# A change to a kernel

A Trainium2 kernel in Tile. Each change is traced through the code before it is run; then its result is given, and at the end why.

## The inputs

From the reference program:

~~~python
D_MODEL = 1024
BATCH = 1
SEQ = 256
DEPTH = 2
GRID_W = 64
CTX_LEN = 256
CHUNK = 128
A_GROUP_DIM = 128
A_GROUPS = D_MODEL // A_GROUP_DIM
D_A = A_GROUPS * A_GROUP_DIM
R_HEADS = 4
R_QK_DIM = D_MODEL // 8
R_V_DIM = D_MODEL // 4
D_RQK = R_HEADS * R_QK_DIM
D_RV = R_HEADS * R_V_DIM
D_IN = 2 * D_A + 2 * D_RQK + 2 * D_RV + 2 * D_MODEL
KV_START = 2 * D_A + D_RQK
KV_END = KV_START + D_RQK + D_RV
ROPE_BASE = 10000.0
MOE_GROUPS = 4
EXPERTS_PER_GROUP = 8
N_EXPERTS = MOE_GROUPS * EXPERTS_PER_GROUP
TOP_K = 2
EXPERT_FF = D_MODEL // 2
MOE_BLOCK = 128
EPS = 1e-6
kernel_name = 'hybrid_sgu_retention_hmoe_dit'
_drawn_inputs = setup_inputs
def setup_inputs(seed: int = 0) -> dict:
    key = jax.random.key(seed)
    ks = jax.random.split(key, 24)
    f32 = jnp.float32
    d = D_MODEL
    def nrm(k, shape, s):
        return jax.random.normal(k, shape, f32) * s
    base_logit = jnp.log(2.0 ** (5.0 + jnp.arange(R_HEADS, dtype=f32)) - 1.0)
    return {
        'x': nrm(ks[0], (BATCH, SEQ, d), 1.0),
        'c': nrm(ks[1], (BATCH, d), 1.0),
        'ctx': nrm(ks[2], (BATCH, CTX_LEN, d), 1.0),
        'c_ctx': nrm(ks[3], (d,), 1.0),
        'w_ada': nrm(ks[4], (DEPTH, d, 6 * d), 0.5 * d ** -0.5),
        'b_ada': nrm(ks[5], (DEPTH, 6 * d), 0.02),
        'g_mix': 1.0 + nrm(ks[6], (DEPTH, d), 0.02),
        'g_ffn': 1.0 + nrm(ks[7], (DEPTH, d), 0.02),
        'w_in': nrm(ks[8], (DEPTH, d, D_IN), d ** -0.5),
        'w_s': nrm(ks[9], (DEPTH, A_GROUPS, CHUNK, CHUNK), CHUNK ** -0.5),
        'b_s': 1.0 + nrm(ks[10], (DEPTH, A_GROUPS, CHUNK), 0.02),
        'g_sgu': 1.0 + nrm(ks[11], (DEPTH, D_A), 0.02),
        'decay_logit': base_logit + nrm(ks[12], (DEPTH, 2, R_HEADS), 0.1),
        'w_pa': nrm(ks[13], (DEPTH, D_A, d), D_A ** -0.5),
        'w_pb': nrm(ks[14], (DEPTH, D_RV, d), D_RV ** -0.5),
        'w_out': nrm(ks[15], (DEPTH, d, d), d ** -0.5),
        'w_group': nrm(ks[16], (DEPTH, d, MOE_GROUPS), d ** -0.5),
        'b_group': nrm(ks[17], (DEPTH, MOE_GROUPS), 0.01),
        'w_erouter': nrm(ks[18], (DEPTH, d, N_EXPERTS), d ** -0.5),
        'b_erouter': nrm(ks[19], (DEPTH, N_EXPERTS), 0.01),
        'w1': nrm(ks[20], (DEPTH, N_EXPERTS, d, EXPERT_FF), d ** -0.5),
        'w3': nrm(ks[21], (DEPTH, N_EXPERTS, d, EXPERT_FF), d ** -0.5),
        'w2': nrm(ks[22], (DEPTH, N_EXPERTS, EXPERT_FF, d), EXPERT_FF ** -0.5),
        'g_final': 1.0 + nrm(ks[23], (d,), 0.02),
    }
def setup_inputs(seed=0):
    import zlib
    import numpy as np
    out = dict(_drawn_inputs(seed))
    spreads = {}
    factors = {'g_mix': 4.774,
     'g_ffn': 3.173,
     'b_s': 5.356,
     'g_sgu': 8.0,
     'b_group': 8.0,
     'b_erouter': 6.847,
     'g_final': 2.905}
    for name, (base, spread) in spreads.items():
        noise = np.random.default_rng([zlib.crc32(name.encode()), seed]).standard_normal(out[name].shape)
        drawn = base * np.exp(spread * noise) if base else spread * noise
        out[name] = jnp.asarray(drawn.astype(out[name].dtype))
    for name, factor in factors.items():
        out[name] = (out[name] * factor).astype(out[name].dtype)
    return out
~~~

## The kernel

This version passes the check below. Parts that the changes do not touch are left out, as marked.

~~~python
import math
from contextlib import ExitStack
import numpy as np
import concourse.bass as bass
import concourse.tile as tile
from concourse import mybir
from concourse.masks import make_identity
from concourse._compat import with_exitstack
F32 = mybir.dt.float32
F32R = mybir.dt.float32r
BF16 = mybir.dt.bfloat16
I32 = mybir.dt.int32
# ... lines 13 to 17 left out
P = 128
D = 1024
KD = D // P
NX = 256
NTOK = 512
# ... lines 23 to 26 left out
EXPERTS = 32
# ... lines 28 to 30 left out
CAP = 64
NBLK = EXPERTS + 16
EPS = 1e-6
U0, VA0, Q0, K0, V0, GR0, GA0, GB0 = 0, 1024, 2048, 2560, 3072, 4096, 5120, 6144
LOW = -3.0e38
PRE = (({29: 1, 52: 1, 55: 1, 57: 1, 60: 1, 62: 2, 64: 1, 68: 2, 76: 1}, 5, 9),
       ({4: 1, 8: 2, 12: 1, 18: 1, 33: 1, 38: 1, 47: 1, 50: 2, 58: 1, 59: 1, 60: 1, 61: 1, 63: 1, 65: 1, 73: 1, 74: 1, 75: 1}, 2, 12))
HEAD = 3
RING = (25, 35)
KEPT = [dict(zip((*range(a, a + 5), *range(b, b + 4)), ("raw", "raw", "raw") + 3 * ("whi", "wlo"))) for a, b in ((12, 19), (24, 29))]
@with_exitstack
def hybrid_kernel(
    ctx: ExitStack,
    tc: tile.TileContext,
    x_d, c_d, ctx_d, cctx_d, w_ada, b_ada, g_mix, g_ffn, w_in, w_s, b_s, g_sgu, decay,
    w_pa, w_pb, w_out, w_group, b_group, w_erouter, b_erouter, w1, w3, w2, g_final, rot_d, out_d,
    dump=None,
):
    nc = tc.nc
    depth = w_in.shape[0]
    V, S, G, T = nc.vector, nc.scalar, nc.gpsimd, nc.tensor
    const = ctx.enter_context(tc.tile_pool(name="const", bufs=1))
    u4 = ctx.enter_context(tc.tile_pool(name="u4", bufs=33))
    wp = ctx.enter_context(tc.tile_pool(name="wp", bufs=3))
    a4 = ctx.enter_context(tc.tile_pool(name="a4", bufs=4))
    t2 = ctx.enter_context(tc.tile_pool(name="t2", bufs=7))
    sm = ctx.enter_context(tc.tile_pool(name="sm", bufs=1))
    ps = ctx.enter_context(tc.tile_pool(name="ps", bufs=8, space=PSUM))
    dr = ctx.enter_context(tc.tile_pool(name="dr", bufs=1, space=DRAM))
    ctx.enter_context(tc.manual_schedule(engines={mybir.EngineType.PE, mybir.EngineType.SP}))
    cnt = [0]
    def nm(s):
        cnt[0] += 1
        return f"{s}_{cnt[0]}"
    def bank():
        return ps.tile([P, 512], F32, tag="mm", name=nm("mm"))
    def t2t(shape=(P, 512), dt=F32):
        return t2.tile(list(shape), dt, tag="t2", name=nm("t2"))
    def a4t(shape=(P, D), dt=F32):
        return a4.tile(list(shape), dt, tag="a4", name=nm("a4"))
    def u4t(shape=(P, D), dt=F32):
        return u4.tile(list(shape), dt, tag="u4", name=nm("u4"))
    def small(shape, dt=F32, tag=None, bufs=2):
        return sm.tile(list(shape), dt, tag=tag, name=nm(tag), bufs=bufs)
    def after(inst, gate):
        if gate is not None:
# ... lines 77 to 81 left out
    for t in range(4):
        xt = u4t()
        src = x_d[0, t * P:(t + 1) * P] if t < 2 else ctx_d[0, (t - 2) * P:(t - 1) * P]
        nc.sync.dma_start(xt, src)
        xs.append(xt)
        if t == 0:
            nc.sync.dma_start(crow[0:KD], c_d.rearrange("o (k p) -> (o k) p", p=P))
        elif t == 1:
# ... lines 90 to 95 left out
    G.iota(iota, pattern=[[1, P]], base=0, channel_multiplier=0, allow_small_or_imprecise_dtypes=True)
    after_p = t2t((P, P))
    G.iota(after_p, pattern=[[1, P]], base=0, channel_multiplier=-1, allow_small_or_imprecise_dtypes=True)
    upper = const.tile([P, P], BF16, name="upper")
    V.tensor_scalar(out=upper, in0=after_p, scalar1=0.0, scalar2=None, op0=ALU.is_gt)
# ... lines 101 to 111 left out
    start.enter_context(tc.manual_schedule(engines=ENG3))
    S.activation(first_silu, mhalf, AF.Silu)
    cst = const.tile([P, KD, 2], F32, name="cst")
    cst32 = u4t((P, KD, 32))
    V.memset(cst32, 0.0)
    gcol = const.tile([P, 4, KD], F32, name="gcol")
    biases = [t2t((P, 256)) for _ in range(2)]
    for b in biases:
        G.memset(b, 0.0)
    def rows_turned():
        S.activation(crow, crow, AF.Silu)
        tp = bank()
        T.transpose(tp[:, 0:2 * KD], crow, ident[0:2 * KD, 0:2 * KD])
        V.tensor_copy(cst32[:, :, 0:2], tp[:, 0:2 * KD].rearrange("p (i k) -> p k i", i=2))
        V.tensor_copy(cst, cst32[:, :, 0:2])
        tp = bank()
        T.transpose(tp[:, 0:4 * KD], grow, ident[0:4 * KD, 0:4 * KD])
# ... lines 129 to 135 left out
        V.tensor_scalar(out=ax, in0=dec, scalar1=-1.0, scalar2=None, op0=ALU.mult)
        V.tensor_tensor(out=ax, in0=ax, in1=dec, op=ALU.min)
        S.activation(yy, ax, AF.Exp)
        V.tensor_scalar(out=ax, in0=yy, scalar1=2.0, scalar2=None, op0=ALU.add)
        V.reciprocal(ax, ax)
        V.tensor_tensor(out=yy, in0=yy, in1=ax, op=ALU.mult)
        V.tensor_tensor(out=ax, in0=yy, in1=yy, op=ALU.mult)
# ... lines 143 to 146 left out
        V.tensor_tensor(out=acc, in0=acc, in1=yy, op=ALU.mult)
        V.tensor_scalar(out=ax, in0=dec, scalar1=0.0, scalar2=None, op0=ALU.min)
        V.scalar_tensor_tensor(out=lgf, in0=acc, scalar=-2.0, in1=ax, op0=ALU.mult, op1=ALU.add)
        V.tensor_scalar(out=lgs[:, 0], in0=lg[:, :, 1], scalar1=-1.0, scalar2=None, op0=ALU.mult)
        V.tensor_scalar(out=lgs[:, 1], in0=lg[:, :, 0], scalar1=float(NX), scalar2=None, op0=ALU.mult)
        V.tensor_scalar(out=lgs[:, 2], in0=lg[:, :, 1], scalar1=float(NX), scalar2=None, op0=ALU.mult)
# ... lines 153 to 156 left out
        V.tensor_scalar(out=ss, in0=ss, scalar1=1.0 / D, scalar2=EPS, op0=ALU.mult, op1=ALU.add)
# ... lines 158 to 163 left out
        S.activation(junk, xt, AF.Square, accum_out=ss)
        return rms_of(ss)
    low_by = [V]
    def split_w(raw, shape=(P, 4, 256), view=None):
        hi = wp.tile(list(shape), F32R, tag="whi", name=nm("whi"))
        lo = wp.tile(list(shape), F32R, tag="wlo", name=nm("wlo"))
        rv = raw if view is None else view
        S.activation(hi, rv, AF.Copy)
# ... lines 172 to 183 left out
    def defer(n, fn):
        deferred.append((ticks[0] + n, fn))
# ... lines 186 to 200 left out
    def mm3(out, sh, sl, mh, ml, first, last):
        T.matmul(out, lhsT=sh, rhs=mh, start=first, stop=False)
        T.matmul(out, lhsT=sh, rhs=ml, start=False, stop=False)
        return T.matmul(out, lhsT=sl, rhs=mh, start=False, stop=last)
    coming, ready, taken, layer, units = [], [], [0], [0], []
    def pump(n):
        l = layer[0]
        for _ in range(n):
            j = len(units)
            if j == EXPERTS * 12:
                return
            e, i = divmod(j, 12)
            c = i % 4
            jr = (j if j < 8 else j - 3) % RING[l]
            if 8 <= j < 11:
                tl = a4t((P, 2, 512))
            elif jr in KEPT[l] and j < EXPERTS * 12 - 12:
                tag = KEPT[l][jr]
                tl = wp.tile([P, 2, 512], F32, tag=tag, name=nm(tag))
            else:
                tl = u4t((P, 2, 512))
            if i < 8:
                src = (w1, w3)[i % 2][l, e].rearrange("(a p j) f -> p a j f", p=P, j=2)[:, i // 2]
            else:
                src = w2[l, e].rearrange("(s p) n -> p s n", p=P)[:, c]
                tl = tl.rearrange("p a b -> p (a b)")
            nc.sync.dma_start(tl, src)
            units.append(tl)
    def fill(n):
        while len(ready) < n and coming:
            ready.append(coming.pop(0)())
    def take():
        fill(3)
        taken[0] += 1
        pump(PRE[layer[0]][0].get(taken[0] - 1, 0))
        return ready.pop(0)
    def feat_major(jobs):
        os_ = [bank() for _ in jobs]
# ... lines 239 to 256 left out
    def tok_major(jobs):
        os_ = [bank()[:, 0:256] for _ in jobs]
# ... lines 259 to 262 left out
    def split_act(dst_hi, dst_lo, src, eng=None):
        S.activation(dst_hi, src, AF.Copy)
# ... lines 265 to 271 left out
    def ada_raw(l, v, k, alloc=u4t):
# ... lines 273 to 282 left out
    def ada_first(c):
        o = bank()
        units_ = []
        def load():
            k = len(units_)
            raw = u4t((P, 2, HALF))
            nc.sync.dma_start(raw, w_ada[0, k * P:(k + 1) * P, 0:2 * D].rearrange("p (v n) -> p v n", v=2)[:, :, c * HALF:(c + 1) * HALF])
            units_.append(raw)
        def step(k):
            for v in range(2):
                for j in range(2):
                    g = 32 * (2 * v + j)
                    T.matmul(o[g:g + 32, 0:256], lhsT=cst32[:, k, :], rhs=units_[k][:, v, j * 256:(j + 1) * 256], start=(k == 0),
                             stop=(k == KD - 1), tile_position=(0, g))
        def finish(b):
            r = t2t((P, 256))
            V.tensor_tensor(out=r, in0=o[:, 0:256], in1=b, op=ALU.add)
            o2 = bank()
            for c_ in range(2):
                T.transpose(o2[:, c_ * P:(c_ + 1) * P], r[:, c_ * P:(c_ + 1) * P], ident)
# ... lines 303 to 312 left out
    def ada_steps(l, v):
        streams = 1 if l == depth - 1 and v > 1 else 2
        acc = []
        def step(k):
            raw = raws.pop(0)
            if nexts:
                raws.append(ada_raw(*nexts.pop(0), u4t if ticks[0] < 30 else a4t))
            for i in range(streams):
                if k == 0:
                    acc.append((u4t if ticks[0] < 24 else a4t)((P, 4, 256)))
                if k == 0 and i:
                    S.activation(acc[i], raw, AF.Copy, scale=cst[:, k, i:i + 1])
                elif k == 0:
                    V.tensor_scalar(out=acc[i], in0=raw, scalar1=cst[:, k, i:i + 1], scalar2=None, op0=ALU.mult)
                elif i == 0:
                    V.scalar_tensor_tensor(out=acc[i], in0=raw, scalar=cst[:, k, i:i + 1], in1=acc[i], op0=ALU.mult, op1=ALU.add)
                else:
                    S.activation(raw, raw, AF.Copy, scale=cst[:, k, i:i + 1])
# ... lines 331 to 334 left out
        def finish(b):
            o = bank()
            for i in range(streams):
                for j in range(4):
                    T.matmul(o[32 * j:32 * j + 32, i * 256:(i + 1) * 256], lhsT=ones32, rhs=acc[i][:, j], start=True, stop=True,
# ... lines 340 to 354 left out
        def columns(r):
            o2 = bank()
            for i in range(streams):
                for c_ in range(2):
                    T.transpose(o2[:, (2 * i + c_) * P:(2 * i + c_ + 1) * P], r[:, i, c_ * P:(c_ + 1) * P], ident)
# ... lines 360 to 376 left out
    def router_const(l):
        for i in range(1 if l == depth - 1 else 2):
            o = bank()
            for k in range(KD):
                T.matmul(o[:, 0:36], lhsT=mods[l][:, i, 2, k:k + 1].to_broadcast([P, P]), rhs=wr[:, k], start=(k == 0), stop=(k == KD - 1))
# ... lines 382 to 387 left out
        nc.sync.dma_start(wr[:, :, 0:32], w_erouter[l].rearrange("(k p) n -> p k n", p=P))
        for i in range(2):
            nc.sync.dma_start(rc[:, i, 32:36], b_group[l].partition_broadcast(P))
            nc.sync.dma_start(rc[:, i, 0:32], b_erouter[l].partition_broadcast(P))
    def row_everywhere(tl):
        for hh in range(2):
            o = bank()
            T.matmul(o, lhsT=ones32[0:1, 0:1].to_broadcast([1, P]), rhs=tl[0:1, hh * 512:(hh + 1) * 512], start=True, stop=True)
            S.activation(tl[:, hh * 512:(hh + 1) * 512], o, AF.Copy)
    def load_gating(l):
        wsT = u4t((P, 8, P))
        wsr = u4t((P, 8, P))
        bsb = u4t((P, 8, P))
        nc.sync.dma_start(wsr, w_s[l].rearrange("g p q -> p g q"))
        nc.sync.dma_start(bsb, b_s[l].rearrange("g p -> (g p)").partition_broadcast(P).rearrange("q (g p) -> q g p", g=8))
        def turn():
            for hh in range(2):
                o = bank()
                for g in range(4):
                    T.transpose(o[:, g * P:(g + 1) * P], wsr[:, hh * 4 + g], ident)
                V.tensor_copy(wsT[:, hh * 4:hh * 4 + 4], o.rearrange("p (g q) -> p g q", g=4))
        return wsT, bsb, turn
    ms = {}
    def mod_slices(l, pc):
        r = []
        for i in range(1 if l == depth - 1 else 2):
            tl = t2t((P, 2, 256))
            nc.sync.dma_start(tl, ada_d[l][i].rearrange("(v n) -> v n", v=6)[2:5:2, pc * 256:(pc + 1) * 256].partition_broadcast(P))
            r.append(tl)
# ... lines 417 to 422 left out
    def plan(l):
# ... lines 424 to 426 left out
        for kh, src, cols in ([(kh, w_in, VA0 + pc * 256) for pc, kh in va_order]
                              + [(kh, w_in, U0 + pc * 256) for pc in range(4) for kh in range(2)]
                              + [(kh, w, c0 + pc * 256) for pc in range(4) for w, c0 in ((w_in, GA0), (w_pa, 0)) for kh in range(2)]):
            coming.append(lambda kh=kh, src=src, cols=cols: piece(src[l], cols, kh))
# ... lines 431 to 437 left out
    for l in range(depth):
# ... lines 439 to 441 left out
        nt = 2 if last else 4
# ... lines 443 to 445 left out
        def normed(ts):
            r = []
            for t in ts:
# ... lines 449 to 451 left out
                r.append(xx)
            return r
        def turned_in(xx):
            xi = [u4t((P, 4, NX)) for _ in range(2)]
            for tt in range(2):
                for hh in range(2):
                    o = bank()
                    for k in range(4):
                        T.transpose(o[:, k * P:(k + 1) * P], xx[tt][:, (hh * 4 + k) * P:(hh * 4 + k + 1) * P], ident)
                    dst = xi[hh][:, :, tt * P:(tt + 1) * P]
                    if hh:
                        S.activation(dst, o.rearrange("p (k n) -> p k n", k=4), AF.Copy)
# ... lines 464 to 471 left out
        def turned_bank(xx, o, kp, tt):
            for k in range(2):
                T.transpose(o[:, k * NX + tt * P:k * NX + (tt + 1) * P], xx[tt][:, (2 * kp + k) * P:(2 * kp + k + 1) * P], ident)
        def modulated_bank(i, o, tl, dst, kp, ways):
            for step in range(3):
                for k, w in ((2 * kp, ways[0]), (2 * kp + 1, ways[1])):
# ... lines 478 to 481 left out
                    elif step == 0:
                        V.tensor_scalar(out=h, in0=src, scalar1=sc, scalar2=sh, op0=ALU.mult, op1=ALU.add)
                    elif step == 1 and w[1] == "S":
                        S.activation(hi, h, AF.Copy)
                    elif step == 1:
# ... lines 487 to 489 left out
        if not last:
# ... lines 491 to 502 left out
            for k in range(KD):
                hk = u4t((P, 2, NTOK), F32R)
                hx.append((hk[:, 0], hk[:, 1]))
# ... lines 506 to 508 left out
            todo_ = list(range(KD))
# ... lines 510 to 529 left out
            for pc in range(HEAD):
                b2 = [bank() for _ in range(nt // 2)]
                tok_half([(hx, t * P) for t in range(nt)], [b2[t // 2][:, t % 2 * 256:(t % 2 + 1) * 256] for t in range(nt)], 0, True, next_step)
                part = u4t((P, 4, 256))
                for t2_ in range(2):
                    S.activation(part[:, 2 * t2_:2 * t2_ + 2], b2[t2_].rearrange("p (t n) -> p t n", t=2), AF.Copy)
                first.append(part)
            start.close()
            raws.append(ada_raw(*nexts.pop(0)))
# ... lines 539 to 543 left out
        else:
            def pairs():
                r = []
                for k in range(KD):
                    if k % 2 == 0:
                        hk = u4t((P, 2, 2, NX), F32R)
                    r.append((hk[:, k % 2, 0], hk[:, k % 2, 1]))
                return r
            hx, hc, xc = pairs(), pairs(), []
            os_ = [bank() for _ in range(KD // 2)]
# ... lines 554 to 556 left out
            for kp in range(KD // 2):
                if kp % 2 == 0:
                    tl = u4t((P, 4, NX))
# ... lines 560 to 565 left out
            def ctx_part(kp):
                if kp % 2 == 0:
                    xc.append(u4t((P, 4, NX)))
                o = bank()
# ... lines 570 to 576 left out
            def ada_rest():
                ada_planned([(1, v) for v in range(2, 6)])
                raws.append(ada_raw(*nexts.pop(0), a4t))
# ... lines 580 to 587 left out
        wsT, bsb = gating[0:2]
        va = [u4t() for _ in range(nt)]
        lo = small([P, 4, 40], tag="lo", bufs=1)
        stats = lo.rearrange("p a b -> p (a b)")[:, 0:96].rearrange("p (t c s) -> p t c s", t=4, c=4)
        for pc in range(4):
            if not last and pc < HEAD:
                os_ = [bank()[:, 0:256] for _ in tj]
# ... lines 595 to 599 left out
            else:
                os_, _ = tok_major(tj)
# ... lines 602 to 609 left out
        V.tensor_scalar(out=vr[:, 0:nt], in0=mv[:, 0:nt, 1], scalar1=EPS, scalar2=None, op0=ALU.add)
# ... lines 611 to 614 left out
        def act_tiles():
            r = []
            per = NTOK // nq
            for k in range(KD):
                if k % per == 0:
                    tl = u4t((P, per, 2, nq), F32R)
                r.append((tl[:, k % per, 0], tl[:, k % per, 1]))
            return r
        yT = act_tiles()
        for pc in range(4):
            os_, _ = feat_major(fj)
            gus = []
            for gg in range(2):
                gu = t2t()
                S.activation(gu[:, 0:nq], os_[gg][:, 0:nq], AF.Gelu_apprx_tanh)
                gus.append(gu)
            def gate_u(pc=pc, gus=gus):
                for gg in range(2):
                    g = pc * 2 + gg
                    s = bank()
                    for t in range(nt):
                        T.matmul(s[:, t * P:(t + 1) * P], lhsT=va[t][:, g * P:(g + 1) * P], rhs=wsT[:, g], start=True, stop=True)
                    y = t2t()
                    yv = y[:, 0:nq].rearrange("p (t q) -> p t q", q=P)
                    V.scalar_tensor_tensor(out=yv, in0=s[:, 0:nq].rearrange("p (t q) -> p t q", q=P),
                                           scalar=gcol[:, depth + l, g:g + 1],
                                           in1=bsb[:, g:g + 1].to_broadcast([P, nt, P]), op0=ALU.mult, op1=ALU.add)
# ... lines 642 to 645 left out
        for pc in range(4):
            if pc == 2:
                rd = u4t((P, 4, NX))
                nc.sync.dma_start(rd[:, 0:2], rot_d)
                G.iota(rd[:, 2:4], pattern=[[-P, 2], [1, NX]], base=0, channel_multiplier=-1, allow_small_or_imprecise_dtypes=True)
            os_, _ = feat_major(fj)
            sg = []
            for f in range(2):
                s = t2t()
                S.activation(s[:, 0:nq], os_[f][:, 0:nq], AF.Sigmoid)
                sg.append(s)
            os_, _ = feat_major([(f, yT, 0, nq) for f in range(2)])
            for f in range(2):
                if len(mg) * nq % 1024 == 0:
                    mgt = u4t((P, 1024 // nq, nq))
# ... lines 661 to 665 left out
        for h in range(HEADS):
# ... lines 667 to 675 left out
            os_, _ = feat_major(qkj)
# ... lines 677 to 730 left out
            def back(h=h, yb=yb):
                for f in range(2):
                    o = bank()
                    for t in range(nt):
                        T.transpose(o[:, t * P:(t + 1) * P], yb[:, t, f * P:(f + 1) * P], ident)
                    split_act(yT[2 * h + f][0], yT[2 * h + f][1], o[:, 0:nq], V)
            defer(1 if h or last else 2, scores)
            os_, _ = tok_major(kvj)
# ... lines 739 to 741 left out
            os_, _ = tok_major(tj)
# ... lines 743 to 747 left out
        for pc in range(4):
# ... lines 749 to 751 left out
            for f in range(2):
                if len(sgb) * nq % 1024 == 0:
                    sgt = u4t((P, 1024 // nq, nq))
                s = sgt[:, len(sgb) % (1024 // nq)]
                S.activation(s, os_[f][:, 0:nq], AF.Sigmoid)
                sgb.append(s)
        mT = []
        for _ in range(ns):
            tls = [u4t((P, 2, 2, NX), F32R) for _ in range(KD // 2)]
            mT.append([(tls[k // 2][:, k % 2, 0], tls[k // 2][:, k % 2, 1]) for k in range(KD)])
        flush()
        routing = ExitStack()
        routing.enter_context(tc.manual_schedule(engines=ENG3))
        for pc in range(4):
            os_, gate_b = feat_major([(f, yT, 0, nq) for f in range(2)])
            m = [t2t() for _ in range(2)]
# ... lines 768 to 776 left out
        for t in range(nt):
            if l == 0:
                rt = u4t()
# ... lines 780 to 782 left out
            res.append(rt)
        split = nt == 4
        h2 = [u4t() for _ in range(nt)]
        h2h, h2l = {}, {}
        V.memset(lo[:, :, 36:40], LOW)
        lr = small([P, 4, 36], tag="lr", bufs=1)
        oh = small([P, 4, 2, EXPERTS], tag="oh", bufs=1)
        ohs = small([P, 4, EXPERTS], BF16, tag="ohs", bufs=1)
# ... lines 791 to 803 left out
        def turned(pc, ts):
            o = bank()
            for j, t in enumerate(ts):
                for f in range(2):
                    T.transpose(o[:, (2 * j + f) * P:(2 * j + f + 1) * P], h2[t][:, pc * 256 + f * P:pc * 256 + (f + 1) * P], ident)
            r = t2t()
            n = 2 * len(ts) * P
            S.activation(r[:, 0:n], o[:, 0:n], AF.Copy)
            return r
        def logits(pc, ts, r, o):
            for j, t in enumerate(ts):
                for f in range(2):
                    T.matmul(o[:, t * 36:(t + 1) * 36], lhsT=r[:, (2 * j + f) * P:(2 * j + f + 1) * P], rhs=wr[:, 2 * pc + f],
                             start=(f == 0), stop=(f == 1))
        def route_piece(pc):
            rs_ = [turned(pc, (2 * i, 2 * i + 1)) for i in range(ns)]
            def rest():
                o = bank()
# ... lines 822 to 829 left out
        for pc in range(3):
            os_, _ = tok_major([(mT[t // 2], t % 2 * P) for t in range(nt)])
# ... lines 832 to 834 left out
        wts = [take() for _ in range(2)]
        sh2 = []
        for i in range(ns):
            tl = u4t()
            nc.sync.dma_start(tl, ada_d[l][i, 3 * D:4 * D].partition_broadcast(P))
            sh2.append(tl)
        pump(PRE[l][1])
        def out_tile(t):
            o = bank()
# ... lines 844 to 853 left out
        def scaled(t):
            S.activation(h2[t], h2[t], AF.Copy, scale=rs4[:, t:t + 1])
            G.tensor_tensor(out=h2[t], in0=h2[t], in1=sh2[t // 2], op=ALU.add)
        def first_part(t):
            h2h[t] = u4t((P, D), F32R)
            S.activation(h2h[t], h2[t], AF.Copy)
        def second_part(t, eng):
            h2l[t] = u4t((P, D), F32R)
            eng.tensor_tensor(out=h2l[t], in0=h2[t], in1=h2h[t].bitcast(F32), op=ALU.subtract)
# ... lines 863 to 865 left out
        lob = bank()
        tr = {}
        flush()
        for op in ("o0 r o1 R t0 o2 l0 t1 o3 l1 t2 l2 t3 l3" if nt == 4 else "o0 r t0 o1 R l0 t1 l1").split():
            if op == "r":
                rest = route_piece(2)
            elif op == "R":
                rest()
            elif op[0] == "o":
                gate_c = out_tile(int(op[1]))
            elif op[0] == "t":
# ... lines 877 to 879 left out
                if not split:
                    if t:
                        scaled(t - 1)
                elif t:
# ... lines 884 to 888 left out
        if split:
# ... lines 890 to 894 left out
        V.tensor_tensor(out=lrv, in0=lrv, in1=lob[:, 0:nt * 36].rearrange("p (t e) -> p t e", e=36), op=ALU.add)
        V.tensor_tensor(out=lrv, in0=lrv, in1=rs4[:, 0:nt, None].to_broadcast([P, nt, 36]), op=ALU.mult)
        V.tensor_tensor(out=lo[:, 0:nt, 0:36].rearrange("p (s t) e -> p s t e", t=2), in0=lrv.rearrange("p (s t) e -> p s t e", t=2),
                        in1=rc[:, 0:ns, None, :].to_broadcast([P, ns, 2, 36]), op=ALU.add)
# ... lines 899 to 909 left out
        V.tensor_tensor(out=goh[:, 0:nt], in0=iota[:, None, 0:GROUPS].to_broadcast([P, nt, GROUPS]),
                        in1=gf[:, 0:nt].to_broadcast([P, nt, GROUPS]), op=ALU.is_equal)
        V.tensor_scalar(out=goh[:, 0:nt], in0=goh[:, 0:nt], scalar1=-LOW, scalar2=LOW, op0=ALU.mult, op1=ALU.add)
        ein = lr[:, :, 0:EXPERTS]
        V.tensor_tensor(out=ein[:, 0:nt].rearrange("p t (g e) -> p t g e", g=GROUPS),
                        in0=lo[:, 0:nt, 0:32].rearrange("p t (g e) -> p t g e", g=GROUPS),
                        in1=goh[:, 0:nt, :, None].to_broadcast([P, nt, GROUPS, PER_GROUP]), op=ALU.add)
# ... lines 917 to 921 left out
        V.tensor_tensor(out=oh[:, 0:nt].rearrange("p t j e -> p (t j) e"),
                        in0=iota[:, None, 0:EXPERTS].to_broadcast([P, 2 * nt, EXPERTS]),
                        in1=ef[:, 0:nt].rearrange("p t j -> p (t j)")[:, :, None].to_broadcast([P, 2 * nt, EXPERTS]), op=ALU.is_equal)
        V.tensor_tensor(out=ohs[:, 0:nt], in0=oh[:, 0:nt, 0], in1=oh[:, 0:nt, 1], op=ALU.add)
        pp = bank()
        for t in range(nt):
            for s in range(t + 1):
                T.matmul(pp[:, t * EXPERTS:(t + 1) * EXPERTS], lhsT=ones_bf if s < t else upper, rhs=ohs[:, s],
                         start=(s == 0), stop=(s == t))
        pc_ = bank()
        for t in range(nt):
            T.matmul(pc_[:, 0:EXPERTS], lhsT=ones_bf, rhs=ohs[:, t], start=(t == 0), stop=(t == nt - 1))
        negm = small([P, 4, 1], tag="negm", bufs=1)
        V.tensor_scalar(out=negm[:, 0:nt], in0=gm[:, 0:nt, 0:1], scalar1=-1.0, scalar2=None, op0=ALU.mult)
# ... lines 936 to 938 left out
        V.tensor_tensor(out=dex[:, 0:nt], in0=em[:, 0:nt, 1:2], in1=em[:, 0:nt, 0:1], op=ALU.subtract)
# ... lines 940 to 942 left out
        W = 2 * nt
        sel = t2t((P, 4, 2, EXPERTS))
        selv = sel[:, 0:nt].rearrange("p t j e -> p (t j) e")
        ohv = oh[:, 0:nt].rearrange("p t j e -> p (t j) e")
        efv = ef.rearrange("p t j -> p (t j)")[:, 0:W]
        pos = small([P, 8], tag="pos", bufs=1)
        for j in range(2):
            V.tensor_tensor(out=sel[:, 0:nt, j], in0=oh[:, 0:nt, j], in1=pp[:, 0:nt * EXPERTS].rearrange("p (t e) -> p t e", e=EXPERTS),
                            op=ALU.mult)
        V.tensor_reduce(out=pos[:, 0:W], in_=selv, axis=X, op=ALU.add)
        isov = small([P, 8], tag="isov", bufs=1)
        V.tensor_scalar(out=isov[:, 0:W], in0=pos[:, 0:W], scalar1=float(CAP), scalar2=None, op0=ALU.is_ge)
        slot = small([P, 8], tag="slot", bufs=1)
        V.scalar_tensor_tensor(out=slot[:, 0:W], in0=efv, scalar=float(CAP), in1=pos[:, 0:W], op0=ALU.mult, op1=ALU.add)
        V.scalar_tensor_tensor(out=slot[:, 0:W], in0=isov[:, 0:W], scalar=65536.0, in1=slot[:, 0:W], op0=ALU.mult, op1=ALU.add)
        def place(base, n, dst):
            for t in range(nt):
                V.tensor_scalar(out=dst[:, t, 0:n], in0=iota[:, 0:n], scalar1=base[:, 2 * t:2 * t + 1], scalar2=None, op0=ALU.is_equal)
                V.scalar_tensor_tensor(out=dst[:, t, 0:n], in0=iota[:, 0:n], scalar=base[:, 2 * t + 1:2 * t + 2], in1=dst[:, t, 0:n].bitcast(F32),
                                       op0=ALU.is_equal, op1=ALU.add)
        def dispatch_some(pm, n, xg, hh, o=None, ks=range(4)):
            o = o or bank()
            for k in ks:
                for t in range(nt):
                    T.matmul(o[:, k * n:(k + 1) * n], lhsT=h2[t].rearrange("t (a p j) -> t a j p", p=P, j=2)[:, hh * 2 + k // 2, k % 2], rhs=pm[:, t, 0:n].bitcast(F32),
                             start=(t == 0), stop=(t == nt - 1))
            if ks[-1] == 3:
                S.activation(xg[:, hh * 4:hh * 4 + 4, 0:n], o[:, 0:4 * n].rearrange("p (k n) -> p k n", k=4), AF.Copy)
            return o
        def gather(pm, n, hh, o=None, ts=range(nt)):
            o = o or bank()
            for t in ts:
                for part in range(2):
                    T.matmul(o[0:n, :], lhsT=pm[:, t, 0:n], rhs=(h2l if part else h2h)[t][:, hh * 512:(hh + 1) * 512],
                             start=(t == 0 and part == 0), stop=(t == nt - 1 and part == 1))
            return o
        def gathered(o, n):
            y = t2t()
            V.tensor_copy(y[0:n], o[0:n])
            return y
        def spread(y, n, xg, hh):
            o = bank()
            for k in range(4):
                T.transpose(o[:, k * n:(k + 1) * n], y[0:n].rearrange("n (a p j) -> n a j p", p=P, j=2)[:, k // 2, k % 2], ident[0:n, 0:n])
            S.activation(xg[:, hh * 4:hh * 4 + 4, 0:n], o[:, 0:4 * n].rearrange("p (k n) -> p k n", k=4), AF.Copy)
        def dispatch(pm, n, xg, hh):
            if split:
                spread(gathered(gather(pm, n, hh), n), n, xg, hh)
            else:
                dispatch_some(pm, n, xg, hh)
        def places(base, n):
# ... lines 994 to 999 stand in the diff
            return places(base, P)
        def combine_parts(pm, n, w, pt=None):
            o = bank()
            for t in range(nt):
                T.transpose(o[0:n, t * P:(t + 1) * P], pm[:, t, 0:n].bitcast(F32), ident)
            pt = t2t((P, NTOK), F32R) if pt is None else pt
            S.activation(pt[0:n, 0:nq], o[0:n, 0:nq], AF.Copy)
            m = n // CAP
            o = bank()
            for t in range(nt):
                T.matmul(o[0:n, 0:2 * m], lhsT=pm[:, t, 0:n], rhs=w(t), start=(t == 0), stop=(t == nt - 1))
            sw = small([P, 2], tag="sw", bufs=3)
            for e2 in range(m):
                for n2 in range(2):
                    V.tensor_reduce(out=sw[n2 * 64:(n2 + 1) * 64, e2:e2 + 1], in_=o[e2 * 64:(e2 + 1) * 64, 2 * e2:2 * e2 + 2], axis=X, op=ALU.add)
            return pt, sw
        def expert(xg, s0, wa, wb, wc, mid=None, after_in=None, after_turn=None, banks=1):
            o = bank()
# ... lines 1018 to 1025 stand in the diff
            V.tensor_tensor(out=hh[0:64], in0=o[0:64, :], in1=hh[0:64], op=ALU.mult)
            if after_in:
                after_in()
            o = bank()
            for s in range(4):
                T.transpose(o[:, s * 64:(s + 1) * 64], hh[0:64, s * P:(s + 1) * P], ident[0:64, 0:64])
            hTt = t2t((P, 4, 64))
            S.activation(hTt, o[:, 0:256].rearrange("p (s n) -> p s n", s=4), AF.Copy)
            if after_turn:
                after_turn()
            o = [bank() for _ in range(banks)]
            for s in range(4):
                for n in range(2):
                    T.matmul(o[n % banks][n * 64:(n + 1) * 64, :], lhsT=hTt[:, s], rhs=wc(s)[:, n * 512:(n + 1) * 512],
                             start=(s == 0), stop=(s == 3), tile_position=(0, 64 * n))
            return [o[n % banks][n * 64:(n + 1) * 64, :] for n in range(2)]
        def weighted(o, e2, sw, ys):
            for n in range(2):
                src, w = o[n], sw[n * 64:(n + 1) * 64, e2:e2 + 1]
                dh, dl = (ys[n][e2 * 64:(e2 + 1) * 64, part] for part in range(2))
                S.activation(dh, src, AF.Copy, scale=w)
                V.scalar_tensor_tensor(out=dl, in0=src, scalar=w, in1=dh.bitcast(F32), op0=ALU.mult, op1=ALU.subtract)
        g2 = []
        def collected(pt, ys, n, t, hh):
            o = bank()
            for part in range(2):
                T.matmul(o, lhsT=pt[0:n, t * P:(t + 1) * P], rhs=ys[hh][0:n, part], start=(part == 0), stop=(part == 1))
            return o
        def gated(o, t, hh, eng):
            hs = slice(hh * 512, (hh + 1) * 512)
            y = t2t()
            V.tensor_tensor(out=y, in0=o, in1=g2[t // 2][:, hs], op=ALU.mult)
            eng.tensor_tensor(out=res[t][:, hs], in0=res[t][:, hs], in1=y, op=ALU.add)
        def collect(pt, ys, n, eng):
# ... lines 1060 to 1071 stand in the diff
        oslot = small([P, 8], tag="oslot", bufs=1)
        bend = small([P, 16], tag="bend", bufs=1)
        novi = small([P, 1], I32, tag="novi", bufs=1)
        def weights():
            V.reciprocal(gs[:, 0:nt], gs[:, 0:nt])
            den = small([P, 4, 1], tag="den", bufs=1)
            V.tensor_scalar(out=den[:, 0:nt], in0=dex[:, 0:nt], scalar1=1.0, scalar2=None, op0=ALU.add)
            V.reciprocal(den[:, 0:nt], den[:, 0:nt])
            V.tensor_tensor(out=wgt[:, 0:nt, 0:1], in0=den[:, 0:nt], in1=gs[:, 0:nt], op=ALU.mult)
            V.tensor_tensor(out=wgt[:, 0:nt, 1:2], in0=wgt[:, 0:nt, 0:1], in1=dex[:, 0:nt], op=ALU.mult)
            wt_ = t2t((P, 4, EXPERTS))
            for j in range(2):
                V.tensor_tensor(out=(wt_ if j else wm)[:, 0:nt], in0=oh[:, 0:nt, j],
                                in1=wgt[:, 0:nt, j:j + 1].to_broadcast([P, nt, EXPERTS]), op=ALU.mult)
            V.tensor_tensor(out=wm[:, 0:nt], in0=wm[:, 0:nt], in1=wt_[:, 0:nt], op=ALU.add)
            S.activation(wml[:, 0:nt, :, 0], wm[:, 0:nt], AF.Copy)
            V.tensor_tensor(out=wml[:, 0:nt, :, 1], in0=wm[:, 0:nt], in1=wml[:, 0:nt, :, 0].bitcast(F32), op=ALU.subtract)
            V.tensor_copy(cn, pc_[:, 0:EXPERTS])
        cn = small([P, EXPERTS], tag="cn", bufs=1)
        def blocks():
            ov, oe, zero, os2 = (a for a in [t2t((P, 4, EXPERTS))] for a in (a[:, 0], a[:, 1], a[:, 2], a[:, 3]))
            V.tensor_scalar(out=ov, in0=cn, scalar1=float(CAP), scalar2=None, op0=ALU.is_gt)
            for m in range(2, NTOK // CAP):
# ... lines 1095 to 1099 left out
            V.tensor_tensor(out=selv, in0=ohv, in1=os2[:, None, :].to_broadcast([P, W, EXPERTS]), op=ALU.mult)
            V.tensor_reduce(out=ost[:, 0:W], in_=selv, axis=X, op=ALU.add)
            mq = small([P, 8], tag="mq", bufs=1)
            V.tensor_copy(mq[:, 0:W], isov[:, 0:W])
            for m in range(2, NTOK // CAP):
                V.scalar_tensor_tensor(out=mq[:, 0:W], in0=pos[:, 0:W], scalar=float(CAP * m), in1=mq[:, 0:W], op0=ALU.is_ge, op1=ALU.add)
            rem = small([P, 8], tag="rem", bufs=1)
            V.scalar_tensor_tensor(out=rem[:, 0:W], in0=mq[:, 0:W], scalar=-float(CAP), in1=pos[:, 0:W], op0=ALU.mult, op1=ALU.add)
            blk = small([P, 8], tag="blk", bufs=1)
            V.scalar_tensor_tensor(out=blk[:, 0:W], in0=ost[:, 0:W], scalar=float(EXPERTS - 1), in1=mq[:, 0:W], op0=ALU.add, op1=ALU.add)
            V.tensor_tensor(out=blk[:, 0:W], in0=blk[:, 0:W], in1=efv, op=ALU.subtract)
            V.tensor_tensor(out=blk[:, 0:W], in0=blk[:, 0:W], in1=isov[:, 0:W], op=ALU.mult)
            V.tensor_tensor(out=blk[:, 0:W], in0=blk[:, 0:W], in1=efv, op=ALU.add)
            V.scalar_tensor_tensor(out=oslot[:, 0:W], in0=blk[:, 0:W], scalar=float(CAP), in1=rem[:, 0:W], op0=ALU.mult, op1=ALU.add)
            le = t2t((P, 16, EXPERTS))
            V.tensor_tensor(out=le, in0=iota[:, 0:16, None].to_broadcast([P, 16, EXPERTS]), in1=oe[:, None, :].to_broadcast([P, 16, EXPERTS]), op=ALU.is_ge)
            V.tensor_reduce(out=bend, in_=le, axis=X, op=ALU.add)
            V.tensor_copy(novi, oe[:, EXPERTS - 1:EXPERTS])
# ... lines 1118 to 1165 stand in the diff
                    later.append(1)
                    fill(3)
                    later.clear()
            if e == 1:
                for i in range(ns):
                    tl = u4t()
                    if last:
                        nc.sync.dma_start(tl[0:1], ada_d[l][i:i + 1, 5 * D:6 * D])
                    else:
                        nc.sync.dma_start(tl, ada_d[l][i, 5 * D:6 * D].partition_broadcast(P))
                    g2.append(tl)
# ... lines 1177 to 1187 stand in the diff
            if e2:
                todo = (parts[pr][0], ys)
        if last:
            gfin = u4t()
            nc.sync.dma_start(gfin, g_final.partition_broadcast(P))
        nov = nc.values_load(novi[0:1, 0:1], min_val=0, max_val=16)
        cntr = small([P, 1], tag="cntr", bufs=1)
        V.memset(cntr, 0.0)
        with tc.If(nov > 0):
            with tc.For_i(0, nov, 1):
# ... lines 1198 to 1206 left out
                V.tensor_scalar(out=sb, in0=cntr, scalar1=float(CAP), scalar2=float(EXPERTS * CAP), op0=ALU.mult, op1=ALU.add)
                base = small([P, 8], tag="base")
                V.tensor_scalar(out=base[:, 0:W], in0=oslot[:, 0:W], scalar1=sb, scalar2=None, op0=ALU.subtract)
                pm = places(base, CAP)
                xo = a4t((P, KD, P))
                for hh in range(2):
                    dispatch(pm, CAP, xo, hh)
                wo = t2t((P, 5, EXPERTS))
                we = wo[:, 4:5]
                V.tensor_scalar(out=we[:, 0], in0=iota[:, 0:EXPERTS], scalar1=cur[:, 0:1], scalar2=None, op0=ALU.is_equal)
                V.tensor_tensor(out=wo[:, 0:nt], in0=wm[:, 0:nt], in1=we.to_broadcast([P, nt, EXPERTS]), op=ALU.mult)
# ... lines 1218 to 1220 left out
                S.activation(wcl[:, 0:nt, 0], wc_[:, 0:nt], AF.Copy)
                V.tensor_tensor(out=wcl[:, 0:nt, 1], in0=wc_[:, 0:nt], in1=wcl[:, 0:nt, 0].bitcast(F32), op=ALU.subtract)
                po, so = combine_parts(pm, CAP, lambda t: wcl[:, t])
                ev = nc.values_load(cure[0:1, 0:1], engines=(mybir.EngineType.SP,), min_val=0, max_val=EXPERTS - 1)
                fs = []
                for wd, m in ((w1, KD), (w3, KD), (w2, 4)):
                    src = wd[l, bass.ds(ev, 1)]
# ... lines 1228 to 1230 left out
                    for i in range(4):
                        tl = u4t((P, q, 1024 // q))
                        nc.sync.dma_start(tl, src[:, i])
                        tls.append(tl)
                    fs.append(lambda k, tls=tls, q=q: tls[k // q][:, k % q])
                o = expert(xo, 0, fs[0], fs[1], fs[2])
                yo = [u4t((P, 2, 512), F32R) for _ in range(2)]
# ... lines 1238 to 1240 left out
        with tc.manual_schedule(engines=ENG3) if last else ExitStack():
# ... lines 1242 to 1248 left out
            os_ = {(t, hh): collected(*todo, P, t, hh) for t0 in range(0, nt, 2) for hh in range(2) for t in (t0, t0 + 1)}
# ... lines 1250 to 1258 left out
            S.activation(y10, os_[1, 0], AF.Copy)
# ... lines 1260 to 1266 left out
            if not last:
                xx = [u4t() for _ in range(2)]
# ... lines 1269 to 1284 left out
_INS = ['x', 'c', 'ctx', 'c_ctx', 'w_ada', 'b_ada', 'g_mix', 'g_ffn', 'w_in', 'w_s', 'b_s', 'g_sgu', 'decay_logit',
        'w_pa', 'w_pb', 'w_out', 'w_group', 'b_group', 'w_erouter', 'b_erouter', 'w1', 'w3', 'w2', 'g_final']
def _rotary_table():
# ... lines 1288 to 1292 left out
    ang = np.concatenate([row[:, None] * inv, col[:, None] * inv], axis=-1).T
    co, si = np.cos(ang), np.sin(ang)
    return np.stack([np.concatenate([co, co]), np.concatenate([si, -si])], axis=1).astype(np.float32)
def kernel(**inputs):
# ... lines 1297 to 1300 left out
    for name in _INS + ['rotary']:
        a = _rotary_table() if name == 'rotary' else np.ascontiguousarray(inputs[name])
        arrays[f"in_{name}_dram"] = a
        args.append(nc.dram_tensor(f"in_{name}_dram", a.shape, mybir.dt.from_np(a.dtype), kind="ExternalInput").ap())
    args.append(nc.dram_tensor("out_0_dram", (1, NX, D), F32, kind="ExternalOutput").ap())
# ... lines 1306 to 1309 left out
~~~

## The check

Each version is built for the chip and then run in the instruction-level simulator with its race detector on. The run must end, and the outputs must be finite and agree with the reference within bounds. A version can fail by a data race, a semaphore race, a deadlock, NaN or inf, wrong values, a read of memory that it has not written, or a refusal by the build. The simulator fills memory that was never written with NaN and refuses most reads of bytes that still belong to an earlier tile. Tile gives a tile its slot at its first write; tiles of one tag take their slots in the order in which the code first writes them, while other ready work may be reordered; a deadlock over slots is found when the kernel is built. The race detector takes semaphore waits and drains, with what follows from them, as order. Queue order serves between TensorE's matmuls and transposes, except in the row-tile case below; on another engine it does not order a compute instruction's write after an earlier compute instruction's read, whatever the distance. It also counts as data races, when nothing orders them, two engines on one PSUM bank and 32-partition quadrant, reads included; two matmuls from different row tiles of one tiling mode into one bank and quadrant; and two Pool instructions in which different Q7 cores both read or both write the same 16 partitions, the cores being counted from each operand's start partition. A wait on an engine's compute instruction covers its earlier compute instructions. Most reads of SBUF or PSUM bytes last written under another tensor's name are refused, padding included.

## Change 1, to the kernel above

~~~diff
--- before.py
+++ after.py
@@ -994,6 +994,26 @@
             pm = t2t((P, 4, P), F32R)
             place(base, n, pm)
             return pm
+        def quad_places(q):
+            pm = u4t((P, 4, 256), F32R)
+            for i in range(2):
+                base = small([P, 8], tag="base")
+                V.tensor_scalar(out=base[:, 0:W], in0=slot[:, 0:W], scalar1=-128.0 * (2 * q + i), scalar2=None, op0=ALU.add)
+                place(base, P, pm[:, :, i * P:(i + 1) * P])
+            return pm
+        def quad_tiles():
+            return [a4t((P, 4, 256)), u4t((P, 4, 256))]
+        def quad_block(pm, xq, k, held):
+            if k % 2 == 0:
+                held.append(bank())
+            o = held[-1]
+            for t in range(nt):
+                for part in range(2):
+                    T.matmul(o[:, k % 2 * 256:(k % 2 + 1) * 256],
+                             lhsT=(h2l if part else h2h)[t].rearrange("t (a p j) -> t a j p", p=P, j=2)[:, k // 2, k % 2], rhs=pm[:, t],
+                             start=(t == 0 and part == 0), stop=(t == nt - 1 and part == 1))
+            if k % 2:
+                S.activation(xq[k // 4][:, k % 4 - 1:k % 4 + 1], o.rearrange("p (k n) -> p k n", k=2), AF.Copy)
         def pair_places(pr):
             base = small([P, 8], tag="base")
             V.tensor_scalar(out=base[:, 0:W], in0=slot[:, 0:W], scalar1=-128.0 * pr, scalar2=None, op0=ALU.add)
@@ -1018,8 +1038,9 @@
             for k in range(KD):
                 if mid and k in mid:
                     mid[k]()
+                x = xg[k // 4][:, k % 4] if type(xg) is list else xg[:, k]
                 for h, w in ((0, wb), (1, wa)):
-                    T.matmul(o[h * 64:(h + 1) * 64, :], lhsT=xg[:, k, s0:s0 + 64], rhs=w(k), start=(k == 0), stop=(k == KD - 1),
+                    T.matmul(o[h * 64:(h + 1) * 64, :], lhsT=x[:, s0:s0 + 64], rhs=w(k), start=(k == 0), stop=(k == KD - 1),
                              tile_position=(0, 64 * h))
             hh = t2t()
             S.activation(hh[0:64], o[64:128, :], AF.Silu)
@@ -1060,12 +1081,16 @@
             for t in range(nt):
                 for hh in range(2):
                     gated(collected(pt, ys, n, t, hh), t, hh, eng)
-        pm = pair_places(0)
-        xg = [a4t((P, KD, P)), None]
         if split:
+            pm = quad_places(0)
+            xg = [quad_tiles(), None]
             second_part(3, V)
-            dispatch(pm, P, xg[0], 0)
+            held0 = []
+            for k in range(4):
+                quad_block(pm, xg[0], k, held0)
         else:
+            pm = pair_places(0)
+            xg = [a4t((P, KD, P)), None]
             dispatch(pm, P, xg[0], 0)
         wm = lo[:, :, 0:EXPERTS]
         wml = small([P, 4, EXPERTS, 2], F32R, tag="wml", bufs=1)
@@ -1118,48 +1143,59 @@
         def weights_of(pr):
             return lambda t: wml[:, t, 2 * pr:2 * pr + 2].rearrange("p e s -> p (e s)")
         todo, parts, pms = None, [None] * 17, [pm] + [None] * 16
-        def places_next(pr):
-            pms[pr] = pair_places(pr)
+        def slots_of(pr):
+            return pms[pr // 2][:, :, pr % 2 * P:(pr % 2 + 1) * P] if split else pms[pr]
+        def parts_of(pr):
+            parts[pr] = combine_parts(slots_of(pr), P, weights_of(pr), a4t((P, NTOK), F32R) if pr == EXPERTS // 2 - 1 else None)
+        held = []
+        def blocks_of(q, ks):
+            for k in ks:
+                quad_block(pms[q], xg[q % 2], k, held)
         for e in range(EXPERTS):
             pr, e2 = divmod(e, 2)
+            q, e4 = divmod(e, 4)
             more = pr + 1 < EXPERTS // 2
+            more4 = split and q + 1 < EXPERTS // 4
             half = []
-            def mid(pr=pr):
+            def rest_of_pair():
                 dispatch(pms[0], P, xg[0], 1)
                 weights()
                 routing.close()
-            def gather_rest():
-                ds.append(gathered(gather(pms[0], P, 1), P))
-            def spread_rest():
-                spread(ds[0], P, xg[0], 1)
+            def rest_of_quad():
+                for k in (6, 7):
+                    quad_block(pms[0], xg[0], k, held0)
                 weights()
                 routing.close()
-            ds = []
-            mids = {2: gather_rest, 3: spread_rest} if split else {4: mid}
-            def after_in(e=e, pr=pr, e2=e2, half=half, todo=todo, more=more):
+            mids = {2: lambda: [quad_block(pms[0], xg[0], k, held0) for k in (4, 5)], 3: rest_of_quad} if split else {4: rest_of_pair}
+            def after_in(e=e, pr=pr, e2=e2, q=q, e4=e4, half=half, todo=todo, more=more, more4=more4):
                 if e2 == 0 and todo:
                     collect(*todo, P, G)
-                if e2 == 0 and pr == 0:
-                    parts[0] = combine_parts(pms[0], P, weights_of(0))
-                if more:
+                if e == 0:
+                    parts_of(0)
+                if split:
+                    if more4 and e4 == 1:
+                        blocks_of(q + 1, (0, 1))
+                    elif more4 and e4 == 3:
+                        parts_of(pr + 1)
+                        blocks_of(q + 1, (4,))
+                elif more:
                     if xg[1] is None:
                         xg[1] = a4t((P, KD, P))
                     if e2:
-                        parts[pr + 1] = combine_parts(pms[pr + 1], P, weights_of(pr + 1), a4t((P, NTOK), F32R) if e == EXPERTS - 3 else None)
-                    if split:
-                        half.append(gather(pms[pr + 1], P, e2, None, range(2 + e2)))
-                    else:
-                        half.append(dispatch_some(pms[pr + 1], P, xg[(pr + 1) % 2], e2, None, range(2)))
-            def after_turn(e=e, pr=pr, e2=e2, half=half, more=more):
+                        parts_of(pr + 1)
+                    half.append(dispatch_some(pms[pr + 1], P, xg[(pr + 1) % 2], e2, None, range(2)))
+            def after_turn(e=e, pr=pr, e2=e2, q=q, e4=e4, half=half, more=more, more4=more4):
                 if e == 1:
                     blocks()
                     if last:
                         row_everywhere(g2[0])
-                if more:
-                    if split:
-                        half.append(gathered(gather(pms[pr + 1], P, e2, half[0], range(2 + e2, nt)), P))
-                    else:
-                        dispatch_some(pms[pr + 1], P, xg[(pr + 1) % 2], e2, half[0], range(2, 4))
+                if split:
+                    if e4 == 0:
+                        parts_of(pr + 1)
+                    elif more4:
+                        blocks_of(q + 1, ((2,), (3,), (5, 6, 7))[e4 - 1])
+                elif more:
+                    dispatch_some(pms[pr + 1], P, xg[(pr + 1) % 2], e2, half[0], range(2, 4))
                 if not last and e == EXPERTS - 1:
                     between.enter_context(tc.manual_schedule(engines=ENG3))
                     plan(l + 1)
@@ -1177,11 +1213,13 @@
             pump(12 * (e + 3) - len(units))
             fs = expert_weights(e)
             units[12 * e:12 * e + 12] = [None] * 12
-            if e2 == 0 and more:
-                places_next(pr + 1)
-            o = expert(xg[pr % 2], e2 * 64, *fs, mids if e == 0 else None, after_in, after_turn, 2 if e == EXPERTS - 1 else 1)
-            if more and split:
-                spread(half[1], P, xg[(pr + 1) % 2], e2)
+            if e2 == 0 and more and not split:
+                pms[pr + 1] = pair_places(pr + 1)
+            if e4 == 1 and more4:
+                pms[q + 1] = quad_places(q + 1)
+                xg[(q + 1) % 2] = quad_tiles()
+            o = expert(xg[(q if split else pr) % 2], (e4 if split else e2) * 64, *fs, mids if e == 0 else None, after_in, after_turn,
+                       2 if e == EXPERTS - 1 else 1)
             if e2 == 0:
                 ys = [a4t((P, 2, 512), F32R) for _ in range(2)]
             weighted(o, e2, parts[pr][1], ys)
~~~

### Trace

1. The diff, hunk by hunk.
   - Hunk 1 adds `quad_places` (one `u4` tile, F32R [P,4,256], with two `base` smalls), `quad_tiles` (one `a4` and one `u4`, 4 KiB each) and `quad_block` (one bank per two k values, then an ACT copy).
   - Hunk 2 lets `expert` read `xg` as a list of two tiles.
   - Hunk 3: with `split`, the start builds `quad_places(0)` and `quad_tiles()`, then blocks 0 to 3.
   - Hunk 4 rewrites `mids`, `after_in` and `after_turn`. Blocks for quad q+1 run over experts with e4 = 1, 2, 3, and `parts_of` moves.
   - Hunk 5 builds `quad_places(q + 1)` and `quad_tiles()` when e4 == 1, after the pump, and drops the late `spread`.
   - `RING`, `KEPT`, `PRE` and `bufs=33` stay.

2. Operands of `quad_block`. Matmul output is `o[:, 0:256]` or `o[:, 256:512]`, one bank, full K = 128. The second group's start clears the bank's bits, but the first group is complete and its data stays, as the Trainium skill's PSUM page states. Stationary h2h/h2l and moving `pm` are both F32R. The copy for k = 1 writes `xq[0][:, 0:2]`, k = 3 writes 2:4, k = 5 writes `xq[1][:, 0:2]`, k = 7 writes 2:4. `expert` reads `xg[k // 4][:, k % 4]`, columns e4*64 up to 256. Indices agree.

3. Values of the positions. `slot - 128*(2q+i)` against iota 0..127 gives columns i*128 on. Expert 4q+e4 has slots 64*e4 on in the quad. `slots_of(pr)` takes the right half. Values are right.

4. Does every pair's `parts` exist before `weighted`? At e = 0, `after_in` makes parts 0 and `after_turn` makes parts 1. At e4 = 3 parts pr+1 is made, at e4 = 0 the next. Pair 15 arises at e = 28. None missing. `held` pairs 0,1 then 2,3 then 4,5 then 6,7; the even k opens a bank each time, and it closes.

5. Slots of `a4`. At e = 1: quad 0's tile, two `ys`, quad 1's tile: 4. At e = 28: quad 7's tile, the `pt` of pair 15, and the new `ys` after the old were collected in `after_in`: 4. Units 8 to 10 plus quad 0's tile also make 4, and `ys` follows expert 0. No cycle here.

6. Slots of `u4` in layer 0, where `split` holds. Formerly the expert loop's `u4` tiles before its end were all SP DMA targets (weights and `g2`), so a stalled DMA stood only before other DMAs. Now V writes `pm` and ACT writes `xq[1]` in `u4`. First writes of one tag follow code order, so each waits for every weight tile pumped before it. Question: are those weight tiles all placed by the time PE needs the new tile?

7. First trip, e = 0. Tiles live across it: `res` 4 (`rt = u4t()` for l == 0), `h2h` 4, `h2l` 4, `pm` of quad 0: 13. `pump(12 * (e + 3) - len(units))` brings units to 36 before `expert`. Those in `u4`: j = 0..7 (8), j = 11 (jr 8), j = 12,13,14 (jr 9,10,11), j = 20,21 (jr 17,18), j = 26,27 (jr 23,24), j = 28..35 (jr 0..7), since KEPT[0] holds jr 12..16 and 19..22. Sum: 8+1+3+2+2+8 = 24. Units 8, 9, 10 are in `a4`, the rest in `wp`.

8. `xq[1]` of quad 0 is first written by the copy in `quad_block(..., 5, ...)`, called from `mids[2]`, after that pump in code. It is the tile after those 24. Needed: 13 + 24 + 1 = 38, of 33 slots, so 5 weight tiles must have been released, even with `h2` and `sh2` already gone.

9. What can PE release before it needs `xq[1]`? `expert` at k = 4 reads `xg[1]`, that is `xq[1]`. Before it, k = 0..3 read w1/w3 for k//2 = 0 and 1: units 0, 1, 2, 3. That is 4 releases. The fifth, unit 4, needs k = 4 and 5, which read `xq[1]`. `pm` of quad 0 is still wanted by `parts_of(0)` in `after_in`. After four releases: 13 + 20 live weights = 33, full, with `xq[1]` unplaced. PE is in manual order, so nothing later frees a slot.

10. Is the same seen at e = 1? Live: 12, `xq[1]` of quad 0, `g2` 2: 15; `pm` of quad 0 is free after `parts_of(1)`. Units 12..47 in `u4`: jr 9,10,11; 17,18; 23,24; 0..11; 17,18: 21. With the new `pm`: 15+21+1 = 37, so 4 releases are needed. The in-phase of expert 1 reads j = 12..19, of which only 12, 13, 14 are in `u4`: 3. j = 20 is a w2 unit, read after `after_in`, where `blocks_of(1, (0, 1))` needs the new `pm`. One slot short again.

11. Could a hidden line lower the count? The 12 carried tiles are each made by a printed `u4t` and read later: `h2h`/`h2l` in every `quad_block`, `res` in `gated`. Hidden lines between could add live tiles, which only worsens it. The lines of `expert_weights` are left out; the printed unit layout fixes which unit serves which k.

12. Races: the copy of a finished bank follows its matmuls by a Tile dependency, and two live banks never share. Nothing found.

13. Weighing: the values, indices and `a4` use close. The slot cycle in `u4` (step 9) is fixed by counts, not by timing, and is met first at expert 0, again at expert 1. The build is expected to find that ACT's write of `xq[1]` waits for a slot behind weight tiles, while those still held are released only by matmuls that follow a read of `xq[1]`. The margin is one slot, which leaves some doubt. The forecast is a deadlock.

Verdict before the run: it deadlocks (chance of passing: 17 in 100).

### Result

The version deadlocked.

~~~text
DeadlockException: Deadlock detected!
Tile base_997_6171 (needed by I-6172, InstTensorScalarPtr from kernel.py::1001) is waiting for a slot of tag 'base' of pool 'sm' (bufs=2); all of that tag's slots are held by base_870_5652, base_871_5662.
Tile u4_816_5431 (needed by I-5519, InstActivation from kernel.py::1016) is waiting for a slot of tag 'u4' of pool 'u4' (bufs=33); all of that tag's slots are held by u4_616_4144, u4_628_4221, u4_629_4223, u4_648_4305, u4_693_4642, u4_694_4644, u4_695_4646, u4_696_4648, u4_756_5111, u4_757_5113, u4_758_5115, u4_759_5117, u4_784_5316, u4_785_5318, u4_789_5326, u4_790_5328, u4_791_5330, u4_792_5332, u4_793_5334, u4_794_5336, u4_795_5338, u4_812_5409, u4_817_5432, u4_826_5477, u4_827_5479, u4_828_5481, u4_829_5483, u4_830_5485, u4_831_5487, u4_832_5489, u4_833_5491, u4_834_5493, u4_835_5495.
If the tiles on a line above must be live at the same time, raise bufs= for their tag or give some of them another tag.
  line 1344, in kernel: with tile.TileContext(nc) as tc:
~~~

## Trying a fix

Step 9 found it: `u4_816` is quad 0's `xq[1]`, first written by the copy at line 1016, with all 33 `u4` slots held. Step 10's shortage over quad 1's `pm` needs curing too. `base_997`, at line 1001, waits behind two `base` tiles, probably quad 1's.

~~~diff
--- before.py
+++ after.py
@@ -1003,5 +1003,5 @@
             return pm
         def quad_tiles():
-            return [a4t((P, 4, 256)), u4t((P, 4, 256))]
+            return [u4t((P, 4, 256)), a4t((P, 4, 256))]
         def quad_block(pm, xq, k, held):
             if k % 2 == 0:
@@ -1211,4 +1211,7 @@
                         nc.sync.dma_start(tl, ada_d[l][i, 5 * D:6 * D].partition_broadcast(P))
                     g2.append(tl)
+            if e4 == 1 and more4:
+                pms[q + 1] = quad_places(q + 1)
+                xg[(q + 1) % 2] = quad_tiles()
             pump(12 * (e + 3) - len(units))
             fs = expert_weights(e)
@@ -1216,7 +1219,4 @@
             if e2 == 0 and more and not split:
                 pms[pr + 1] = pair_places(pr + 1)
-            if e4 == 1 and more4:
-                pms[q + 1] = quad_places(q + 1)
-                xg[(q + 1) % 2] = quad_tiles()
             o = expert(xg[(q if split else pr) % 2], (e4 if split else e2) * 64, *fs, mids if e == 0 else None, after_in, after_turn,
                        2 if e == EXPERTS - 1 else 1)
~~~

Quad 0's `u4` half is now written before expert 0's pump. Later, `pm` precedes its pump: 12 carried, 2 `g2`, one half, at most 16 weights and `pm` make 32. The new half follows the pump and fits at 33 once that expert's w2 reads end, so ACT must pass over its waiting copy. The `a4` halves peak at 4. Zero margin and left-out lines are the risks; a pass is likelier than not. Chance of passing: 72 in 100.

The patched version passed the check.

The pass bears out the `xq[1]` cause and shows no later stall; the patched version was not run on a chip. The patch cures the fault by changing the order of first writes, keeping the quads. It gives up some freedom for loads: the pump's `u4` tiles now queue behind the next `pm`. The swap and the earlier `quad_places` were not tested apart. Another place to mend is `bufs`, with space for it. Whose `base` tiles hold the slots stays likely.

## Why change 1 failed

The deciding rule comes from the check's text: tiles of one tag are first written in code order. With PE in manual order, a slot that only a later matmul frees cannot serve an earlier one. Before the change, the printed `u4` tiles in the expert loop were DMA targets, so a full pool delayed loads but no tile that a compute engine had to write for the running expert.

On a chip. The build stops while the instructions are being ordered, so no program exists and nothing reaches a chip.

The trace in hindsight. The forecast was right. Steps 7 to 9 decided it: 13 carried tiles plus 24 weight tiles plus `xq[1]` make 38, and four releases leave 33 held with `xq[1]` outside. The holder list agrees with the 13 carried tiles, which settles step 11's doubt for expert 0. Step 10's second shortage recounts to 37, with four releases needed and three available, but no run shows it separately. The patched version places that `pm` before the pump, and so does not meet that count. Step 13 named the mechanism that the message shows.

To carry over. When a tile written by a compute engine moves into a tag that also carries a prefetched weight ring, count the slots at its first write: live tiles plus every ring tile written earlier in code, less only those that the in-order PE can release before it needs the new tile.
